# A change to a kernel

A Trainium2 kernel in raw Bass. Each change is traced through the code before it is run; then its result is given, and at the end why.

## The inputs

From the reference program:

~~~python
D_MODEL = 1024
BATCH = 1
SEQ = 512
DEPTH = 1
DEC_BATCH = 1
DEC_SEQ = 1024
PAST_LEN = 128
HEAD_DIM = 64
N_HEADS = D_MODEL // HEAD_DIM
A_HEADS = N_HEADS // 2
A_KV_HEADS = 2
A_GROUP = A_HEADS // A_KV_HEADS
A_RADIUS = 128
B_HEADS = N_HEADS - A_HEADS
B_DILATIONS = ((128, 1), (512, 4), (2048, 16))
A_WIDTH = A_HEADS * HEAD_DIM
A_KV_WIDTH = A_KV_HEADS * HEAD_DIM
B_WIDTH = B_HEADS * HEAD_DIM
MIX_WIDTH = A_WIDTH + B_WIDTH
IN_WIDTH = A_WIDTH + 2 * A_KV_WIDTH + 3 * B_WIDTH
N_EXPERTS = 16
N_GROUPS = 4
EXPERTS_PER_GROUP = N_EXPERTS // N_GROUPS
TOP_K = 2
D_EXPERT = 256
D_SHARED = 256
DEEPNORM_ALPHA = (2 * DEPTH) ** 0.25
DEEPNORM_BETA = (8 * DEPTH) ** -0.25
LN_EPS = 1e-5
RMS_EPS = 1e-6
kernel_name = "hybrid_bidir_window_dilated_moe_encoder"
_drawn_inputs = setup_inputs
def setup_inputs(seed: int = 0) -> dict:
    key = jax.random.key(seed)
    ks = jax.random.split(key, 22)
    nrm = jax.random.normal
    f32 = jnp.float32
    col_scale = jnp.concatenate([
        jnp.ones((A_WIDTH + A_KV_WIDTH,), f32),
        jnp.full((A_KV_WIDTH,), DEEPNORM_BETA, f32),
        jnp.ones((2 * B_WIDTH,), f32),
        jnp.full((B_WIDTH,), DEEPNORM_BETA, f32)])
    return {
        "x_prompt": nrm(ks[0], (BATCH, SEQ, D_MODEL), f32),
        "x_sample": nrm(ks[1], (DEC_BATCH, DEC_SEQ, D_MODEL), f32),
        "w_in": nrm(ks[2], (DEPTH, D_MODEL, IN_WIDTH), f32) * D_MODEL ** -0.5 * col_scale,
        "sink_a": nrm(ks[3], (DEPTH, A_HEADS), f32),
        "norm_a": 1.0 + 0.02 * nrm(ks[4], (DEPTH, A_WIDTH), f32),
        "norm_b": 1.0 + 0.02 * nrm(ks[5], (DEPTH, B_WIDTH), f32),
        "w_out": nrm(ks[6], (DEPTH, MIX_WIDTH, D_MODEL), f32) * MIX_WIDTH ** -0.5 * DEEPNORM_BETA,
        "ln1_g": 1.0 + 0.02 * nrm(ks[7], (DEPTH, D_MODEL), f32),
        "ln1_b": 0.02 * nrm(ks[8], (DEPTH, D_MODEL), f32),
        "w_router": nrm(ks[9], (D_MODEL, N_EXPERTS), f32) * D_MODEL ** -0.5,
        "router_bias": 0.01 * nrm(ks[10], (N_EXPERTS,), f32),
        "w_gate": nrm(ks[11], (DEPTH, N_EXPERTS, D_MODEL, D_EXPERT), f32) * D_MODEL ** -0.5,
        "w_up": nrm(ks[12], (DEPTH, N_EXPERTS, D_MODEL, D_EXPERT), f32) * D_MODEL ** -0.5,
        "w_down": nrm(ks[13], (DEPTH, N_EXPERTS, D_EXPERT, D_MODEL), f32) * D_EXPERT ** -0.5 * DEEPNORM_BETA,
        "ws_gate": nrm(ks[14], (DEPTH, D_MODEL, D_SHARED), f32) * D_MODEL ** -0.5,
        "ws_up": nrm(ks[15], (DEPTH, D_MODEL, D_SHARED), f32) * D_MODEL ** -0.5,
        "ws_down": nrm(ks[16], (DEPTH, D_SHARED, D_MODEL), f32) * D_SHARED ** -0.5 * DEEPNORM_BETA,
        "ln2_g": 1.0 + 0.02 * nrm(ks[17], (DEPTH, D_MODEL), f32),
        "ln2_b": 0.02 * nrm(ks[18], (DEPTH, D_MODEL), f32),
    }
def setup_inputs(seed=0):
    import zlib
    import numpy as np
    out = dict(_drawn_inputs(seed))
    spreads = {}
    factors = {}
    for name, (base, spread) in spreads.items():
        noise = np.random.default_rng([zlib.crc32(name.encode()), seed]).standard_normal(out[name].shape)
        drawn = base * np.exp(spread * noise) if base else spread * noise
        out[name] = __import__('jax').numpy.asarray(drawn.astype(out[name].dtype))
    for name, factor in factors.items():
        out[name] = (out[name] * factor).astype(out[name].dtype)
    return out
~~~

## The kernel

This version passes the check below. Parts that the changes do not touch are left out, as marked.

~~~python
import numpy as np
import concourse.bass as bass
from concourse import mybir
from contextlib import ExitStack
FP32 = mybir.dt.float32
FP32R = mybir.dt.float32r
I32 = mybir.dt.int32
U32 = mybir.dt.uint32
ALU = mybir.AluOpType
ACT = mybir.ActivationFunctionType
AX = mybir.AxisListType
P = 128
D = 1024
# ... lines 14 to 30 left out
LATE = TOKENS // ST - EARLY
# ... lines 32 to 35 left out
UNITS = 72
BLOCK = 8
GT = 512
PRE = 6
GROUPS = 9
LAST_GROUPS = 6
# ... lines 42 to 49 stand in the diff
    h = np.arange(1, 17, dtype=np.float32)
    slopes = np.exp2(-8.0 * h / 16).astype(np.float32)
    p = np.arange(P)[:, None]
    hd8 = np.float32(8.0)
    def table(step, ok, slope, mult=None):
        t = -slope * np.abs(step).astype(np.float32)
        if mult is not None:
# ... lines 57 to 68 left out
    row = np.zeros((P, 512), np.float32)
# ... lines 70 to 77 left out
def encoder_layer(nc, x, w_in, sink, norm_a, norm_b, w_out, ln1_g, ln1_b, w_router, router_bias,
# ... lines 79 to 86 left out
    with ctx:
        def isb(name, *shape):
            return ctx.enter_context(nc.sbuf_tensor(name, list(shape), I32))
        def cut(tensor):
            at = [0]
            def take(*dims):
                n = int(np.prod(dims))
                v = tensor[:, at[0]:at[0] + n]
                at[0] += n
                assert at[0] <= tensor.shape[1], (tensor.name, at[0])
                if len(dims) == 2:
                    v = v.rearrange("p (a b) -> p a b", b=dims[1])
                if len(dims) == 3:
                    v = v.rearrange("p (a b c) -> p a b c", b=dims[1], c=dims[2])
                return v
# ... lines 102 to 105 left out
        take, _ = cut(keep)
        cst = take(512)
        ident, tri, iota_p = cst[:, 0:128], cst[:, 128:256], cst[:, 256:384]
# ... lines 109 to 136 left out
        def plain(a):
            return a.bitcast(FP32)
        RAW = 2 * D + KD * D
        with ExitStack() as phase:
# ... lines 141 to 169 left out
            t2 = take(2, 384)
            b_work = phase.enter_context(nc.sbuf_tensor("b_work", [P, 7088], FP32))
# ... lines 172 to 178 stand in the diff
        with ExitStack() as phase:
            raw_o_t = phase.enter_context(nc.sbuf_tensor("raw_o", [P, KD * D], FP32))
# ... lines 181 to 185 left out
            with ExitStack() as part:
                part.enter_context(nc.sbuf_tensor("oT0_space", [P, OT0], FP32))
                oT0_hi, oT0_lo = split_pair(part, "oT0", D)
# ... lines 189 to 209 left out
            oT_hi, oT_lo = split_pair(phase, "oT", 2 * D)
            def om_of(t, s):
                return x1T_flat if isinstance(t, int) and t == 1 else om[s]
        GU = KD * 2 * DE
        with ExitStack() as phase:
            phase.enter_context(nc.sbuf_tensor("xg2_space", [P, RAW + 8 * D], FP32))
            xg2 = split_pair(phase, "xgT2", KD * 2 * P)
        d_work = ctx.enter_context(nc.sbuf_tensor("d_work", [P, RAW + TILES * D], FP32))
        take, _ = cut(d_work)
# ... lines 219 to 257 left out
        take, move = cut(d_work)
# ... lines 259 to 265 left out
        bank = [ctx.enter_context(nc.psum_tensor(f"bank{b}", [P, 512], FP32)) for b in range(8)]
        names = """id_loaded c_loaded x_ld0 x_ld1 xt_made xts_ready
            v_made v_ready vb_st0 vb_st1 proj_made proj_hi proj_ready dup_done dup_q ta_loaded t1_loaded t2_loaded
            v1_loaded v2_loaded qk_made biased exp_done pT_made pT_ready pv_made o_ready q_placed steps_begun steps_late zeros_ready y_zeroed
# ... lines 270 to 276 stand in the diff
            cum_need cum_made cum_read ej_ready id_need idm_made table_ready ids_col dst_col gathers_begun stores_begun g_ld late_ld
            gcol_ready ln2_loaded z_var z_eps z_rstd fin_ready out_st0 out_st1""".split()
        names += [f"acc_ld{t}" for t in range(TILES)]
        S = {n: ctx.enter_context(nc.semaphore(n)) for n in names}
# ... lines 281 to 294 left out
        for g in range(3):
# ... lines 296 to 316 left out
            for half in range(2):
                hp = slice(HD * half, HD * half + HD)
                ks = KB[:, half, s0:s0 + L].rearrange("c (g r s) -> c r g s", r=4, s=P)
                for r in range(4):
                    off = P * (1 - b)
                    q = [(Q[(3 + g) % 2][:, 0] if half else Q4)[:, part, P * r:P * r + P] for part in range(2)]
                    kinds.append((2, half, q[0], q[1], [(L // 4, ks[:, r])], L // 4, t2[:, half, off:off + L // 4],
# ... lines 324 to 330 stand in the diff
                return stage_part, sums
            return stage_part.rearrange("p (r s) -> p r s", r=4), sums.rearrange("p (s r) -> p r s", r=4)
        FIRST = [("k", 0), ("k", 1), ("k", 2), ("q", 0), ("q", 1), ("k", 0)]
        def proj_plan(ranges):
            plan = {}
            for n, (a, b) in enumerate(ranges):
# ... lines 337 to 350 stand in the diff
            return (u - UNITS, i + 1, False) if not last else None
        LATE0 = EARLY + 6
# ... lines 353 to 360 left out
        def _(sp):
# ... lines 362 to 368 left out
            def wait(sem, value):
                sp.wait_ge(S[sem], value)
                if not isinstance(value, int):
                    sp.sem_inc(S["steps_begun"], 1)
            sp.dma_start(xin[:, 0, :], x_t[0]).then_inc(x_ld[0], 16)
            sp.dma_start(ident, const[:, 0:P]).then_inc(S["id_loaded"], 16)
# ... lines 375 to 382 left out
            def load_qa(i, m):
                wait("wq_lo", 2 * m)
                load_w(QA0 + i * HD, QA0 + 256 + i * HD)
            def load_qb(i, m):
                wait("wq_lo", 2 * m)
                load_w(QB0 + i * P, QB0 + HD + i * P)
            def load_kb(i, m):
                wait("wq_lo", 2 * m)
# ... lines 391 to 418 left out
            def dup(n, what, g, slot, keys):
                wait("proj_ready", n + 1)
                cols = slice(GT * g, GT * g + GT)
                for half in range(2):
                    rows = slice(HD * half, HD * half + HD)
                    for part in range(2):
                        src = plain(stage[part][rows, :])
                        if what == "k":
                            sp.dma_start(plain(keys[HD * part:HD * part + HD, half, cols]), src)\
                              .then_inc(S["dup_done"], 16)
                        else:
                            for other in range(2):
                                sp.dma_start(plain(Q[slot][HD * other:HD * other + HD, half, part, :]), src)\
                                  .then_inc(S["dup_q"], 16)
# ... lines 433 to 463 left out
            for n in range(PRE - 1):
# ... lines 465 to 467 left out
            def store_o(b, i):
                kind, g = BLOCKS[b]
                wait("o_ready", i * 18 + 2 * b + 2)
# ... lines 471 to 473 left out
            def dup_pair(n, i):
                what, g, slot = PROJ[n]
                dup(PRE + GROUPS * i + n, what, g, slot, KB)
# ... lines 477 to 479 left out
            def pair(i, last):
                if i == 0:
                    dup(PRE - 1, "k", 0, None, KB)
                else:
                    wait("qk_made", i * UNITS + 1)
                    dup(GROUPS * i + (PRE - 1), "q", 1, 1, None)
                load_v1(i)
                load_v2(i)
                wait("qk_made", i * UNITS + 8)
                dup_pair(0, i)
# ... lines 490 to 501 stand in the diff
                    sp.dma_start(raw_o[:, 4:8, :], w_out[512:1024].rearrange("(k p) n -> p k n", p=P))\
                      .then_inc(S["wo_loaded"], 16)
                store_o(2, i)
                if not last:
                    wait("biased", i * UNITS + 24)
                    sp.dma_start(tA, tab_a[i + 1]).then_inc(S["ta_loaded"], 16)
# ... lines 508 to 515 stand in the diff
                    sp.dma_start(odt[0], od_t[0]).then_inc(od_ld[0], 16)
                    dup_pair(5, i)
                else:
                    dup_pair(4, i)
                    store_o(3, i)
                    wait("qk_made", i * UNITS + 36)
                    load_qa(i + 1, 3 * i + 5)
                    wait("qk_made", i * UNITS + 40)
                    dup_pair(5, i)
                    store_o(4, i)
                store_o(5, i)
                if last:
                    sp.wait_ge(S["dup_q"], 128 * 6 * PAIRS)
                    sp.dma_start(odt[1], od_t[1]).then_inc(od_ld[1], 16)
                    sp.wait_ge(S["merged"], 1)
                    sp.dma_start(odt[0], od_t[2]).then_inc(od_ld[0], 16)
                if not last:
                    dup_pair(6, i)
                store_o(6, i)
                if not last:
                    wait("qk_made", i * UNITS + 56)
                    dup_pair(7, i)
                store_o(7, i)
                if not last:
                    wait("qk_made", i * UNITS + 68)
                    load_qb(i + 1, 3 * i + 6)
                    wait("biased", i * UNITS + 72)
                    sp.dma_start(t1, tab_1[i + 1]).then_inc(S["t1_loaded"], 16)
                    sp.dma_start(t2, tab_2[i + 1]).then_inc(S["t2_loaded"], 16)
                if last:
                    sp.wait_ge(S["merged"], 2)
                    sp.dma_start(odt[1], od_t[3]).then_inc(od_ld[1], 16)
                if last:
                    wait("qk_made", i * UNITS + 68)
# ... lines 550 to 555 left out
            wait("o_ready", 18 * PAIRS)
            sp.wait_ge(S["pT_ready"], UNITS * PAIRS)
# ... lines 558 to 564 left out
            def c_step(t, s, ok):
                if ok(2) and not (isinstance(t, int) and t < 2):
                    sp.wait_ge(S["merged"], t + 1)
# ... lines 568 to 622 left out
            wait("wg_lo", (more * 2 + 5) * KD)
            load_raw_gu(ws_gate, ws_up)
            def load_late(n):
                wait("xgT_made", (more * 2 + (EARLY + 4 + n)) * 2)
# ... lines 627 to 632 left out
            wait("wd_lo", more * 8 + 20)
# ... lines 634 to 636 left out
            wait("wg_lo", (more * 2 + 6) * KD)
            sp.dma_start(ln2g, ln2_g.partition_broadcast(P)).then_inc(S["ln2_loaded"], 16)
            sp.dma_start(ln2b, ln2_b.partition_broadcast(P)).then_inc(S["ln2_loaded"], 16)
            for half in range(2):
                wait("y_st0" if half == 0 else "y_st1", more * 32 + 64)
# ... lines 642 to 651 left out
        def _(pe):
            def transposes(src, banks, sem):
# ... lines 654 to 656 left out
                last.then_inc(sem, 1)
# ... lines 658 to 693 left out
            def proj(w, g, k, b):
                last = three(bank[b][:], w[0][:, k * P:k * P + P], w[1][:, k * P:k * P + P],
                             xT[:, g, 0, k, :], xT[:, g, 1, k, :], k == 0, k == KD - 1)
                if k == KD - 1:
                    last.then_inc(S["proj_made"], 1)
            pe.wait_ge(S["xts_ready"], TILES)
            pe.wait_ge(S["v_ready"], TILES)
            for n in range(PRE):
                what, g = FIRST[n]
                if n in (0, 3, 5):
                    pe.wait_ge(S["wq_lo"], (2, 0, 0, 4, 0, 6)[n])
                if n >= 2:
                    pe.wait_ge(S["proj_ready"], n - 1)
# ... lines 707 to 710 left out
            def qk(u, i, last):
                kind, half, q_hi, q_lo, k, n, tab, v = kinds[u]
                if u in KEYS:
                    first, per = KEYS[u]
                    pe.wait_ge(S["dup_done"], 64 * (first + (i * 3 if u else 0)))
# ... lines 716 to 726 stand in the diff
                        o = o.rearrange("p (g s) -> p g s", s=P)
                    nc.tensor.matmul(o, q_hi, keys, start=True, stop=False)
                    end = nc.tensor.matmul(o, q_lo, keys, start=False, stop=True)
                    at += c
                end.then_inc(S["qk_made"], 1)
            def pT(u, i, last):
                kind, half, q_hi, q_lo, k, n, tab, v = kinds[u]
                pe.wait_ge(S["exp_done"], i * UNITS + u + 1)
                at = [sum(r for r, _ in v[:c]) for c in range(len(v))]
# ... lines 736 to 742 stand in the diff
                if u == 24:
                    pe.wait_ge(S["v1_loaded"], (i + 1) * 96)
                if u == 32:
                    pe.wait_ge(S["v2_loaded"], (i + 1) * 48)
                pe.wait_ge(S["pT_ready"], i * UNITS + u + 1)
                o = bank[4 + (u // 4) % 2][:, HD * (u % 4):HD * (u % 4) + HD]
                for c, (r, rows) in enumerate(v):
                    end = nc.tensor.matmul(o, probT[0:r, u % 2, P * c:P * c + P], rows,
                                           start=c == 0, stop=c == len(v) - 1)
                if u % 4 == 3:
                    end.then_inc(S["pv_made"], 1)
            def proj_steps(g, i, last):
# ... lines 755 to 762 stand in the diff
                pe.wait_ge(S["om_ready"], t + 1)
# ... lines 764 to 769 stand in the diff
                    pe.wait_ge(S["oT_lo"], 1)
                if c == 0:
                    pe.wait_ge(S["wo_lo"], 2 * k + 2)
                last = three(bank[6 + c][:], oT0_hi[:, k * P:k * P + P], oT0_lo[:, k * P:k * P + P],
                             w_o[:, k, 0, 512 * c:512 * c + 512], w_o[:, k, 1, 512 * c:512 * c + 512],
                             k == 0, k == KD - 1)
                if n == 2 * KD - 1:
# ... lines 777 to 788 stand in the diff
                        pT(*at)
                    pv(g, i)
# ... lines 791 to 796 left out
            pe.wait_ge(S["pT_ready"], UNITS * PAIRS)
            pe.wait_ge(S["wr_loaded"], 64)
            def dxt(src, half, q, n):
# ... lines 800 to 813 left out
                else:
                    pe.wait_ge(S["oT_lo"], TILES)
# ... lines 816 to 818 left out
            def op(t, s, first=False, between=None):
                pe.wait_ge(S["oT_lo"], t + 1)
# ... lines 821 to 823 left out
                if between is not None:
                    order.sort(key=lambda kc: kc[1])
                for k, c in order:
                    if between is not None and (k, c) == (0, 1):
                        between()
                    a, b = s * D + k * P, 512 * c
                    last = three(bank[c][:], oT_hi[:, a:a + P], oT_lo[:, a:a + P],
                                 w_o[:, k, 0, b:b + 512], w_o[:, k, 1, b:b + 512], k == 0, k == KD - 1)
                last.then_inc(S["op_made"], 1)
            def x1t(t, s, first=False, banks=bank[2:4]):
                pe.wait_ge(S["x1_ready"], t + 1)
                if not first:
                    pe.wait_ge(S["x1T_ready"], t)
                transposes(x1s[:, s, :], banks, S["x1T_made"])
            def rt(t, first=False):
                pe.wait_ge(S["x1T_ready"], t + 1)
# ... lines 840 to 976 left out
            end = more * 2 + (EARLY + 4 + LATE - 1)
            for half in range(2):
                ddn(end, LATE % 2, half, LATE0 + LATE - 1)
        @block.scalar
        def _(act):
            def copy(o, i):
                return nc.scalar.activation(o, i, ACT.Copy)
            def two_banks(dst, banks, sem):
                copy(dst[:, 0:4, :], banks[0][:].rearrange("p (k c) -> p k c", c=P))
                copy(dst[:, 4:8, :], banks[1][:].rearrange("p (k c) -> p k c", c=P)).then_inc(sem, 1)
# ... lines 987 to 989 left out
            def xt(t):
                act.wait_ge(S["xt_made"], t + 1)
                dst = xT[:, t // 4, 0, :, P * (t % 4):P * (t % 4) + P]
                for c in range(2):
                    last = copy(dst[:, 4 * c:4 * c + 4, :],
                                bank[2 * (t % 2) + c][:].rearrange("p (k c) -> p k c", c=P))
                last.then_inc(S["xs_hi"], 1)
            def vproj(t):
# ... lines 998 to 1000 left out
                copy(vst[:, s, 0:384], bank[4 + s][:, 0:384])
                copy(vst[:, s, 384:512], bank[6 + s][:, 0:P])
                copy(Va[:, t, :], bank[6 + s][:, P:2 * P]).then_inc(S["v_ready"], 1)
            def w_split(n, w):
                act.wait_ge(S["wraw_ld"], n * 32 + 32)
                for c in range(2):
                    copy(w[0][:, 512 * c:512 * c + 512], raw_w_t[:, 512 * c:512 * c + 512])\
# ... lines 1008 to 1010 left out
            for k in range(KD):
                act.wait_ge(S[f"wv_ld{k}"], 32)
                copy(wv_hi[:, 640 * k:640 * k + 640], raw_v[:, k, :]).then_inc(S["wv_hi"], 1)
# ... lines 1014 to 1021 left out
            def proj_high(n, b, mod4):
                act.wait_ge(S["proj_made"], n + 1)
                copy(*by_place(stage[0][:], bank[b][:], mod4)).then_inc(S["proj_hi"], 1)
            for n in range(PRE - 1):
                if n in (1, 2, 3):
                    act.wait_ge(S["dup_done"], 64 * n)
                if n == 4:
                    act.wait_ge(S["dup_q"], 128)
# ... lines 1030 to 1036 stand in the diff
                if what == "dup_q":
                    act.wait_ge(S["dup_q"], 128 * (i * 6 + first))
                else:
                    act.wait_ge(S["dup_done"], 64 * (i * 3 + first))
# ... lines 1041 to 1047 stand in the diff
                act.wait_ge(S["pv_made"], i * 18 + q + 1)
                copy(ost[q // 2 % 3][:, :, q % 2, 0:HD],
                     bank[4 + q % 2][:, 0:4 * HD].rearrange("p (t e) -> p t e", e=HD)).then_inc(S["o_ready"], 1)
            def wo_high(n):
                k, w = n // 2, slice(512 * (n % 2), 512 * (n % 2) + 512)
                if n == 0:
                    act.wait_ge(S["wo_loaded"], 96)
                nc.scalar.activation(w_o[:, k, 0, w], raw_o[:, k, w], ACT.Copy, scale=gains[:, k:k + 1])\
                  .then_inc(S["wo_hi"], 1)
# ... lines 1057 to 1063 stand in the diff
                    for n in range(LAST_GROUPS if last else GROUPS - 1):
                        if end[n] == g - 1:
                            stage_free(n, i)
                            proj_high(GROUPS * i + (PRE + n), (PROJ_BANK_LAST if last else PROJ_BANK)[n], PROJ[n][0] == "k")
# ... lines 1068 to 1079 stand in the diff
                        if g == m + 5:
                            squares(t, t % 2, x1s[:, 1, 0:512])
# ... lines 1082 to 1085 left out
            def merge_exp(t):
                act.wait_ge(S["merge_need"], t + 1)
                nc.scalar.activation(mD, mD, ACT.Exp).then_inc(S["merge_exp"], 1)
            def squares(t, s, junk=bank[7][:]):
                act.wait_ge(S["merged"], t + 1)
                for h in range(2):
                    last = nc.scalar.activation(junk, om_of(t, s)[:, 512 * h:512 * h + 512], ACT.Square,
                                                scale=512 ** -0.5, accum_out=ssq[:, s, h:h + 1])
                    if h == 0:
                        act.drain()
                last.then_inc(S["squares"], 1)
            def scaled(t, s):
                act.wait_ge(S["rms_rstd"], t + 1)
                for h in range(2):
                    last = nc.scalar.activation(om_of(t, s)[:, 512 * h:512 * h + 512], om_of(t, s)[:, 512 * h:512 * h + 512],
                                                ACT.Copy, scale=rms[:, s, h:h + 1])
                last.then_inc(S["om_ready"], 1)
            def norm(t, s):
                squares(t, s)
                scaled(t, s)
            def high(dst, at, step, banks, sem):
                view = dst[:].rearrange("p (k c) -> p k c", c=step)[:, at // step:at // step + KD,
                                                                  at % step:at % step + P]
                copy(view[:, 0:4, :], banks[0][:].rearrange("p (k c) -> p k c", c=P))
                copy(view[:, 4:8, :], banks[1][:].rearrange("p (k c) -> p k c", c=P)).then_inc(sem, 1)
            def oT_high(t, s, banks=bank[5:7], hi=oT_hi):
                act.wait_ge(S["oT_made"], t + 1)
                high(hi, s * D, P, banks, S["oT_hi"])
            def lg(t):
                act.wait_ge(S["lg_made"], t + 1)
                copy(logits[:, t, :], bank[4][:, 0:NE]).then_inc(S["lg_ready"], 1)
            def x1t(t, banks=bank[2:4]):
                act.wait_ge(S["x1T_made"], t + 1)
                two_banks(x1T, banks, S["x1T_ready"])
            def store_x1(t, s):
                act.wait_ge(S["x1_ready"], t + 1)
# ... lines 1122 to 1125 left out
            def c_step(t, s, ok, n=4):
                if ok(1):
                    oT_high(t + 1, 1 - s, bank[2:4] if n == 0 else bank[4:6] if n == 1 else bank[5:7])
                if ok(2) and n > 0:
                    merge_exp(t + 2)
# ... lines 1131 to 1170 left out
            def dn_split(q, n):
# ... lines 1172 to 1178 left out
                for c in range(4):
                    copy(wd_hi[:, 512 * c:512 * c + 512], flat[:, 512 * c:512 * c + 512]).then_inc(S["wd_hi"], 1)
# ... lines 1181 to 1196 left out
            def d_step(q, s, n):
# ... lines 1198 to 1220 left out
                if n == 0:
                    lg(TILES - 1)
                    act.wait_ge(S["lg_ready"], TILES)
                    nc.scalar.activation(score.rearrange("p t e -> p (t e)"), logits.rearrange("p t e -> p (t e)"),
                                         ACT.Exp, scale=-1.0).then_inc(S["lgexp_done"], 1)
# ... lines 1226 to 1240 left out
                copy(h_hi[:, s * 512:s * 512 + 512], hx[:, s, :]).then_inc(S["h_hi"], 1)
# ... lines 1242 to 1280 left out
        def _(dve):
# ... lines 1282 to 1288 left out
            def xt(t):
                dve.wait_ge(S["xs_hi"], t + 1)
                for c in range(2):
                    hi, lo = (xT[:, t // 4, part, 4 * c:4 * c + 4, P * (t % 4):P * (t % 4) + P] for part in range(2))
                    last = V.tensor_tensor(lo, bank[2 * (t % 2) + c][:].rearrange("p (k c) -> p k c", c=P),
                                           plain(hi), ALU.subtract)
                last.then_inc(S["xts_ready"], 1)
            def w_split(n, w):
                for c in range(2):
                    dve.wait_ge(S["wq_hi"], n * 2 + (c + 1))
                    V.tensor_tensor(w[1][:, 512 * c:512 * c + 512], raw_w_t[:, 512 * c:512 * c + 512],
                                    plain(w[0][:, 512 * c:512 * c + 512]), ALU.subtract).then_inc(S["wq_lo"], 1)
            def proj_low(n, b, mod4):
# ... lines 1302 to 1304 left out
                V.tensor_tensor(lo, sums, plain(hi), ALU.subtract).then_inc(S["proj_ready"], 1)
            xt(0)
            xt(1)
            for k in range(KD):
                dve.wait_ge(S["wv_hi"], k + 1)
                V.tensor_tensor(wv_lo[:, 640 * k:640 * k + 640], raw_v[:, k, :],
                                plain(wv_hi[:, 640 * k:640 * k + 640]), ALU.subtract).then_inc(S["wv_made"], 1)
# ... lines 1312 to 1316 left out
            for n in range(PRE - 1):
# ... lines 1318 to 1320 left out
            def bias(u, i, last):
                kind, half, q_hi, q_lo, k, n, tab, v = kinds[u]
                if u in (0, 24, 32):
                    dve.wait_ge(S[("ta_loaded", "t1_loaded", "t2_loaded")[kind]], i * 16 + 16)
                if u % BLOCK == 0:
# ... lines 1326 to 1332 stand in the diff
            def pT(u, i):
                v, n = kinds[u][7], kinds[u][5]
                dve.wait_ge(S["pT_made"], i * UNITS + u + 1)
# ... lines 1336 to 1342 left out
            def wo_low(n):
                k, w = n // 2, slice(512 * (n % 2), 512 * (n % 2) + 512)
                dve.wait_ge(S["wo_hi"], n + 1)
                V.scalar_tensor_tensor(w_o[:, k, 1, w], raw_o[:, k, w], gains[:, k:k + 1],
                                       plain(w_o[:, k, 0, w]), ALU.mult, ALU.subtract).then_inc(S["wo_lo"], 1)
# ... lines 1348 to 1358 stand in the diff
                            proj_low(GROUPS * i + (PRE + n), (PROJ_BANK_LAST if last else PROJ_BANK)[n], PROJ[n][0] == "k")
                    if g in splits(last):
                        m = splits(last)[g]
                        w_split(3 * i + (3 + m), (w_q, w_k, w_q)[m])
# ... lines 1363 to 1369 stand in the diff
                                dve.wait_ge(S["wr_loaded"], 64)
                                V.tensor_scalar(nsink, nsink, -1.0, None, ALU.mult)
# ... lines 1372 to 1378 left out
            def low(dst, hi, at, step, banks, sem):
                dv, hv = (a[:].rearrange("p (k c) -> p k c", c=step)[:, at // step:at // step + KD,
                                                                   at % step:at % step + P]
                          for a in (dst, hi))
                for c in range(2):
                    last = V.tensor_tensor(dv[:, 4 * c:4 * c + 4, :],
                                           banks[c][:].rearrange("p (k c) -> p k c", c=P),
                                           plain(hv[:, 4 * c:4 * c + 4, :]), ALU.subtract)
                last.then_inc(sem, 1)
            def oT_low(t, s, banks=bank[5:7], hi=oT_hi, lo=oT_lo):
                dve.wait_ge(S["oT_hi"], t + 1)
                low(lo, hi, s * D, P, banks, S["oT_lo"])
# ... lines 1391 to 1398 left out
            def ln1_stats(t, s):
# ... lines 1400 to 1403 left out
                V.bn_aggr(mv[:, s, :], bst.rearrange("p a b -> p (a b)")).then_inc(S["ln_var"], 1)
            def ln1_apply(t, s, n):
                dve.wait_ge(S["ln_rstd"], t + 1)
                if n is not None:
                    dve.wait_ge(x1_st[s], n)
                    dve.wait_ge(S["x1T_made"], t - 1)
                V.scalar_tensor_tensor(res, res, mv[:, s, 0:1], ln1g, ALU.subtract, ALU.mult)
                dve.drain()
                V.scalar_tensor_tensor(x1s[:, s, :], res, rstd[:, s, :], ln1b, ALU.mult, ALU.add)\
                 .then_inc(S["x1_ready"], 1)
            def heads(s):
                return odt[s].rearrange("p (k h e) -> p k h e", k=3, e=OW)
            def merge_max(t, s, n):
# ... lines 1417 to 1421 left out
                V.tensor_tensor(mD[:, 0:2, :], mM, nm[:, 0:2, :], ALU.subtract)
                V.tensor_tensor(mD[:, 2, :], mM[:, 1, :], nm[:, 2, :], ALU.subtract)
                V.tensor_tensor(mD[:, 3, :], mM[:, 0, :], nsink, ALU.subtract).then_inc(S["merge_need"], 1)
            def merge_factors(t, s):
                dve.wait_ge(S["merge_exp"], t + 1)
# ... lines 1427 to 1436 left out
            def merge_rows(t, s, parts=(0, 1, 2)):
# ... lines 1438 to 1444 left out
                if 2 in parts:
# ... lines 1446 to 1448 left out
                    V.tensor_tensor(om_of(t, s)[:, 512:1024], om_of(t, s)[:, 512:1024], junk2, ALU.add).then_inc(S["merged"], 1)
# ... lines 1450 to 1510 left out
            def h_low(q, s):
                dve.wait_ge(S["h_hi"], q + 1)
                V.tensor_tensor(h_lo[:, s * 512:s * 512 + 512], hx[:, s, :],
                                plain(h_hi[:, s * 512:s * 512 + 512]), ALU.subtract).then_inc(S["h_lo"], 1)
# ... lines 1515 to 1701 left out
            end = more * 2 + (EARLY + 4 + LATE - 1)
# ... lines 1703 to 1710 left out
        def _(pool):
            G = nc.gpsimd
# ... lines 1713 to 1716 left out
            def c_step(t, s, ok, k=None):
                if ok(2):
                    pool.wait_ge(S["squares"], t + 3)
                    rsqrt(rms[:, s, :], ssq[:, s, :], eps_rms).then_inc(S["rms_rstd"], 1)
                if ok(-1):
                    pool.wait_ge(S["ln_var"], t)
                    rsqrt(rstd[:, 1 - s, :], mv[:, 1 - s, 1:2], eps_ln).then_inc(S["ln_rstd"], 1)
                if k is not None:
                    pool.wait_ge(S["wg_hi"], k + 1)
                    w = bass.ds(k * 512, 512)
                    G.tensor_tensor(gu1[1][:, w], raw_gu.rearrange("p k f -> p (k f)")[:, w],
                                    plain(gu1[0][:, w]), ALU.subtract).then_inc(S["wg_lo"], 1)
            def place_queries(i, g, last):
                slot, u = Q[(3 + g) % 2], i * UNITS + 24 + 16 * g
                for half in range(2):
                    pool.wait_ge(S["qk_made"], u + 4 * half + 4)
                    if half == 0 and g < 2:
                        pool.wait_ge(S["wq_lo"], 2 * (3 * i + 4 + (0 if last else g + 1)))
                    if half == 1:
                        pool.wait_ge(S["q_placed"], 6 * i + 2 * g + 1)
                    for part in range(2):
                        to = (slot[:, 0] if half else Q4)[:, part, :]
                        end = G.tensor_copy(to.rearrange("c (r s) -> c r s", r=4),
                                            plain(slot[:, half, part, :]).rearrange("c (s r) -> c r s", r=4))
                    end.then_inc(S["q_placed"], 1)
# ... lines 1742 to 1798 left out
            end = more * 2 + (EARLY + 3)
# ... lines 1800 to 1832 left out
~~~

## The check

Each version is built for the chip and then run in the instruction-level simulator with its race detector on. The run must end, and the outputs must be finite and agree with the reference within bounds. A version can fail by a data race, a semaphore race, a deadlock, NaN or inf, wrong values, a read of memory that it has not written, or a refusal by the build. The simulator fills memory that was never written with NaN and refuses most reads of bytes that still belong to an earlier tile. The race detector takes semaphore waits and drains, with what follows from them, as order. Queue order serves between TensorE's matmuls and transposes, except in the row-tile case below; on another engine it does not order a compute instruction's write after an earlier compute instruction's read, whatever the distance. It also counts as data races, when nothing orders them, two engines on one PSUM bank and 32-partition quadrant, reads included; two matmuls from different row tiles of one tiling mode into one bank and quadrant; and two Pool instructions in which different Q7 cores both read or both write the same 16 partitions, the cores being counted from each operand's start partition. A wait on an engine's compute instruction covers its earlier compute instructions. Most reads of SBUF or PSUM bytes last written under another tensor's name are refused, padding included.

## Change 1, to the kernel above

~~~diff
--- before.py
+++ after.py
@@ -42,8 +42,8 @@
 WO_UNITS = (36, 37, 38, 39, 40, 41, 42, 43, 50, 51, 52, 53, 54, 55, 56, 57)
 MERGES = (46, 57, 62)
 OT_UNIT = 55
-OP_UNIT = 58
-OP_UNITS = 12
+OP_UNIT = 59
+OP_UNITS = 8
 OT0 = 10752
 BIG = 3.0e38
 def constants():
@@ -172,7 +172,7 @@
             take, _ = cut(b_work)
             V1 = take(14, P)
             V2 = take(TILES, P)
-            prob = take(2, 384)
+            prob_all = take(2 * 384)
             probT = take(2, 384)
             ost = [take(4, 2, OW) for _ in range(3)]
             zeros = take(256)
@@ -270,7 +270,7 @@
             o_st0 o_st1 o_st2 wo_loaded wr_loaded ln1_loaded
             wv_ld0 wv_ld1 wv_ld2 wv_ld3 wv_ld4 wv_ld5 wv_ld6 wv_ld7 wv_hi wv_made xs_hi wraw_ld wq_hi wq_lo wo_hi wo_lo
             od_ld0 od_ld1 xr_ld0 xr_ld1 x1_st0 x1_st1 op_made res_done oT_made oT_hi oT_lo om_ready
-            merge_need merge_exp merged squares rms_rstd ln_var ln_rstd x1_ready x1T_made x1T_ready
+            oT0_made oT0_hi oT0_lo merge_need merge_exp merged squares rms_rstd ln_var ln_rstd x1_ready x1T_made x1T_ready
             lg_made lg_ready lgexp_done
             rows_ld rows1_ld base_ld acc_st acc_copied wg_ld wd_ld wg_hi wg_lo wd_hi wd_lo xgT_made xg_hi xg_lo gx_made sg_ready
             hx_made h_hi h_lo dx_made y_read0 y_read1 y_st0 y_st1
@@ -324,7 +324,7 @@
                                   [(P, V2[:, s0 // P + r * nb + c, hp]) for c in range(nb)]))
         assert len(kinds) == UNITS
         BLOCKS = [(0, g) for g in range(3)] + [(k, g) for g in range(3) for k in (1, 2)]
-        PROJ = [("q", 2, 0), ("k", 1, None), ("q", 0, 1), ("k", 2, None), ("q", 1, 0), ("q", 2, 1),
+        PROJ = [("q", 2, 0), ("q", 0, 1), ("k", 1, None), ("k", 2, None), ("q", 1, 0), ("q", 2, 1),
                 ("k", 0, None), ("q", 0, 0), ("q", 1, 1)]
         def by_place(stage_part, sums, mod4):
             if not mod4:
@@ -337,14 +337,27 @@
                 for k in range(KD):
                     plan.setdefault(a + k * (b - a + 1) // KD, []).append((n, k))
             return plan
-        PLAN = proj_plan([(0, 5), (6, 11), (12, 17), (18, 24), (25, 31), (33, 40), (41, 51), (52, 61), (62, 71)])
-        PLAN_LAST = proj_plan([(0, 5), (6, 10), (11, 16), (17, 24), (25, 33), (35, 46)])
+        PLAN = proj_plan([(0, 6), (8, 13), (14, 18), (19, 24), (25, 31), (33, 40), (41, 51), (52, 61), (62, 71)])
+        PLAN_LAST = proj_plan([(0, 6), (8, 13), (14, 18), (19, 23), (24, 30), (32, 46)])
         def group_end(plan):
             return {n: max(s for s, ms in plan.items() if any(m[0] == n for m in ms))
                     for n in {m[0] for ms in plan.values() for m in ms}}
         def splits(last):
             end = group_end(PLAN_LAST if last else PLAN)
-            return {end[0] + 2: 0} if last else {end[0] + 2: 0, end[3] + 2: 1, end[5] + 2: 2}
+            return {end[0] + 1: 0} if last else {end[0] + 1: 0, end[3] + 2: 1, end[5] + 2: 2}
+        THREE = 34
+        def begun(g, i, last):
+            if last and g == THREE - 1:
+                steps = (2, 3)
+            else:
+                steps = (3,) if last and g >= THREE else (2,)
+            return [at for at in (unit_at(g + d, i, last) for d in steps) if at is not None]
+        def score_at(u, last, n):
+            b = (0, 1, 7)[(u - THREE) % 3] if last and u >= THREE else u % 2
+            return bank[b][:, 0:n]
+        def prob_at(u, last, n):
+            c = 256 * ((u - THREE) % 3) if last and u >= THREE else 384 * (u % 2)
+            return prob_all[:, c:c + n]
         def unit_at(u, i, last):
             if u < UNITS:
                 return u, i, last
@@ -490,12 +503,12 @@
                 store_o(0, i)
                 if not last:
                     load_kb(i + 1, 3 * i + 4)
+                wait("qk_made", i * UNITS + 16)
                 dup_pair(1, i)
                 store_o(1, i)
-                wait("qk_made", i * UNITS + 16)
                 dup_pair(2, i)
                 if last:
-                    sp.wait_ge(S["proj_made"], PRE + GROUPS * i + 3)
+                    sp.wait_ge(S["proj_made"], PRE + GROUPS * i + 2)
                     for c, part in enumerate((w_out[0:256], w_out[256:512])):
                         sp.dma_start(raw_o[HD * c:HD * c + HD, 0:4, :],
                                      part.rearrange("(i p) n -> p i n", p=HD)).then_inc(S["wo_loaded"], 16)
@@ -508,8 +521,8 @@
                 dup_pair(3, i)
                 wait("qk_made", i * UNITS + 24)
                 if last:
+                    dup_pair(4, i)
                     store_o(3, i)
-                    dup_pair(4, i)
                     store_o(4, i)
                     sp.wait_ge(o_st[0], 16 * 11 + 16)
                     sp.wait_ge(o_st[1], 16 * 11 + 16)
@@ -716,11 +729,13 @@
                 if u in QUERIES:
                     first, per = QUERIES[u]
                     pe.wait_ge(S["dup_q"], 128 * (first + i * 6))
+                if last and u == THREE + 2:
+                    pe.wait_ge(S["proj_ready"], GROUPS * i + PRE + 5)
                 if kind == 2 and u % 4 == 0:
                     pe.wait_ge(S["q_placed"], 6 * i + 2 * ((u - 32) // 16) + half + 1)
                 at = 0
                 for c, keys in k:
-                    o = bank[u % 2][:, at:at + c]
+                    o = score_at(u, last, n)[:, at:at + c]
                     if kind == 1:
                         o = o.rearrange("p (b r s) -> p b r s", r=4, s=16)
                     elif kind == 2:
@@ -736,7 +751,7 @@
                 for c in sorted(range(len(v)), key=lambda c: -v[c][0]):
                     r = v[c][0]
                     end = nc.tensor.transpose(bank[2 + u % 2][0:r, P * c:P * c + P],
-                                              prob[:, u % 2, at[c]:at[c] + r], ident)
+                                              prob_at(u, last, n)[:, at[c]:at[c] + r], ident)
                 end.then_inc(S["pT_made"], 1)
             def pv(u, i):
                 kind, half, q_hi, q_lo, k, n, tab, v = kinds[u]
@@ -755,8 +770,8 @@
                 for n, k in (PLAN_LAST if last else PLAN).get(g, []):
                     if k == 0:
                         pe.wait_ge(S["proj_ready"], GROUPS * i + (PRE + n - (n != 5)))
-                        if n in (2, 6, 7):
-                            pe.wait_ge(S["wq_lo"], i * 6 + (8, 10, 12)[(2, 6, 7).index(n)])
+                        if n in (1, 6, 7):
+                            pe.wait_ge(S["wq_lo"], i * 6 + (8, 10, 12)[(1, 6, 7).index(n)])
                     what, group, slot = PROJ[n]
                     proj(w_q if what == "q" else w_k, group, k, (PROJ_BANK_LAST if last else PROJ_BANK)[n])
             def ot(t, s, banks=bank[5:7]):
@@ -764,6 +779,11 @@
                 if t > 2:
                     pe.wait_ge(S["oT_lo"], t)
                 transposes(om_of(t, s), banks, S["oT_made"])
+            def ot_half(h, sem):
+                for c in range(4):
+                    end = nc.tensor.transpose(bank[6][:, P * c:P * c + P],
+                                              om_of(0, 0)[:, 512 * h + P * c:512 * h + P * c + P], ident)
+                end.then_inc(sem, 1)
             def op_first(n):
                 k, c = n % KD, n // KD
                 if n == 0:
@@ -777,12 +797,16 @@
                     last.then_inc(S["op_made"], 1)
             def pair(i, last):
                 for g in range(UNITS):
-                    if (at := unit_at(g + 2, i, last)) is not None:
+                    for at in begun(g, i, last):
                         qk(*at)
                     proj_steps(g, i, last)
                     if last and g == OT_UNIT:
                         pe.wait_ge(S["proj_ready"], PRE + GROUPS * i + LAST_GROUPS)
-                        ot(0, 0, bank[6:8])
+                        pe.wait_ge(S["om_ready"], 1)
+                        ot_half(0, S["oT0_made"])
+                    if last and g == OT_UNIT + 2:
+                        pe.wait_ge(S["oT0_lo"], 1)
+                        ot_half(1, S["oT_made"])
                     if last and OP_UNIT <= g < OP_UNIT + OP_UNITS:
                         op_first(g - OP_UNIT)
                     if (at := unit_at(g + 1, i, last)) is not None:
@@ -1030,7 +1054,7 @@
                 proj_high(n, FIRST_BANK[n], False)
                 if n == 2:
                     w_split(2, w_k)
-            STAGE_FREE = [("dup_q", 2), ("dup_q", 3), ("dup_done", 5), ("dup_q", 4), ("dup_done", 6),
+            STAGE_FREE = [("dup_q", 2), ("dup_q", 3), ("dup_q", 4), ("dup_done", 5), ("dup_done", 6),
                           ("dup_q", 5), ("dup_q", 6), ("dup_done", 7)]
             def stage_free(n, i):
                 what, first = STAGE_FREE[n] if i + n else ("dup_done", 4)
@@ -1041,7 +1065,7 @@
             def exps(u, i, last):
                 act.wait_ge(S["biased"], i * UNITS + u + 1)
                 n, o = kinds[u][5], ost[u // BLOCK % 3][:, u % 4, kinds[u][1], :]
-                nc.scalar.activation(prob[:, u % 2, 0:n], prob[:, u % 2, 0:n], ACT.Exp, scale=-1.0,
+                nc.scalar.activation(prob_at(u, last, n), prob_at(u, last, n), ACT.Exp, scale=-1.0,
                                      bias=o[:, HD:HD + 1], accum_out=o[:, HD + 1:HD + 2])\
                   .then_inc(S["exp_done"], 1)
             def results(q, i):
@@ -1057,7 +1081,7 @@
             def pair(i, last):
                 end = group_end(PLAN_LAST if last else PLAN)
                 for g in range(UNITS):
-                    if g == 0:
+                    if g == (0 if i else 2):
                         act.wait_ge(S["dup_done"], 64 * (i * 3 + (4 if i else 3)))
                         act.wait_ge(S["dup_q"], 128 * (i * 6 + (1 if i else 2)))
                         proj_high(GROUPS * i + PRE - 1, FIRST_BANK[PRE - 1], i == 0)
@@ -1068,12 +1092,16 @@
                     if g in splits(last):
                         m = splits(last)[g]
                         w_split(3 * i + (3 + m), (w_q, w_k, w_q)[m])
-                    if (at := unit_at(g + 2, i, last)) is not None:
+                    for at in begun(g, i, last):
                         exps(*at)
                     if last and g in WO_UNITS:
                         wo_high(WO_UNITS.index(g))
                     if last and g == OT_UNIT + 1:
-                        oT_high(0, 0, bank[6:8], oT0_hi)
+                        act.wait_ge(S["oT0_made"], 1)
+                        copy(oT0_hi[:, 0:512], bank[6][:]).then_inc(S["oT0_hi"], 1)
+                    if last and g == OT_UNIT + 3:
+                        act.wait_ge(S["oT_made"], 1)
+                        copy(oT0_hi[:, 512:1024], bank[6][:]).then_inc(S["oT_hi"], 1)
                     for t, m in enumerate(MERGES if last else ()):
                         if g == m + 1:
                             merge_exp(t)
@@ -1326,7 +1354,7 @@
                     b = u // BLOCK
                     dve.wait_ge(S[("o_st0", "o_st1", "o_st2")[b % 3]], i * 48 + (b // 3 * 16 + 16))
                 dve.wait_ge(S["qk_made"], i * UNITS + u + 1)
-                V.tensor_tensor_reduce(out=prob[:, u % 2, 0:n], in0=bank[u % 2][:, 0:n], in1=tab,
+                V.tensor_tensor_reduce(out=prob_at(u, last, n), in0=score_at(u, last, n), in1=tab,
                                        scale=-(HD ** -0.5), scalar=BIG, op0=ALU.add, op1=ALU.min,
                                        accum_out=ost[u // BLOCK % 3][:, u % 4, half, HD:HD + 1])\
                  .then_inc(S["biased"], 1)
@@ -1348,11 +1376,11 @@
             def pair(i, last):
                 end = group_end(PLAN_LAST if last else PLAN)
                 for g in range(UNITS):
-                    if (at := unit_at(g + 2, i, last)) is not None:
+                    for at in begun(g, i, last):
                         bias(*at)
                     if (at := unit_at(g + 1, i, last)) is not None:
                         pT(*at[0:2])
-                    if g == 0:
+                    if g == (0 if i else 2):
                         proj_low(GROUPS * i + PRE - 1, FIRST_BANK[PRE - 1], i == 0)
                     for n in range(LAST_GROUPS if last else GROUPS - 1):
                         if end[n] == g - 1:
@@ -1363,7 +1391,13 @@
                     if last and g in WO_UNITS:
                         wo_low(WO_UNITS.index(g))
                     if last and g == OT_UNIT + 1:
-                        oT_low(0, 0, bank[6:8], oT0_hi, oT0_lo)
+                        dve.wait_ge(S["oT0_hi"], 1)
+                        V.tensor_tensor(oT0_lo[:, 0:512], bank[6][:], plain(oT0_hi[:, 0:512]), ALU.subtract)\
+                         .then_inc(S["oT0_lo"], 1)
+                    if last and g == OT_UNIT + 3:
+                        dve.wait_ge(S["oT_hi"], 1)
+                        V.tensor_tensor(oT0_lo[:, 512:1024], bank[6][:], plain(oT0_hi[:, 512:1024]), ALU.subtract)\
+                         .then_inc(S["oT_lo"], 1)
                     for t, m in enumerate(MERGES if last else ()):
                         if g == m:
                             if t == 0:
~~~

### Trace

1. The diff, hunk by hunk.
- `OP_UNIT` 58→59, `OP_UNITS` 12→8: steps of `op_first` in the last pair.
- `prob` becomes the flat `prob_all`, the same 768 elements.
- Three new semaphores: `oT0_made`, `oT0_hi`, `oT0_lo`.
- `PROJ` entries 1 and 2 swap; new `PLAN`, `PLAN_LAST`; first split at `end[0] + 1`.
- `begun`, `score_at`, `prob_at`: in the last pair, units from 34 run three ahead, in banks 0, 1, 7 and `prob_all` slots of 256.
- SP: `qk_made` +16 moves before `dup_pair(1, i)`; `proj_made` wait +3→+2; `dup_pair(4)` before `store_o(3)` when last.
- PE: `proj_ready` wait at u = 36; `wq_lo` waits at n = 1; `ot(0, 0)` becomes two `ot_half` through bank 6.
- ACT: `STAGE_FREE` reordered; the PRE−1 evacuation at g = 2 for i = 0; two copies into `oT0_hi`.
- DVE: the same move to g = 2; two subtracts into `oT0_lo`.

2. Group ends, from `a + k*(b-a+1)//8`. PLAN: n0 at 0,0,1,2,3,4,5,6, end 6; n1 8–13; n2 14–18; n3 19–24. PLAN_LAST: ends 6, 13, 18, 23, 30; n5 spans 32 to 32+7·15//8 = 45. Evacuation runs at `end[n] + 1`.

3. The move to g = 2 for i = 0. PE step 0: `begun` gives qk(2), then n = 0, k = 0 meets `pe.wait_ge(S["proj_ready"], GROUPS * i + (PRE + n - (n != 5)))` = 5. `pT(1)` follows in step 0, `pT(2)` in step 1 and `pT(3)` in step 2, so DVE reaches `proj_low` of number 5 at g = 2 without a cycle. ACT's waits there, `dup_done` 192 and `dup_q` 256, come from dups before `pair`. Does n = 0 write the bank that number 5 still holds until g = 2? `FIRST_BANK` and `PROJ_BANK` are left out. SP's `dup(PRE - 1, "k", 0, None, KB)` waits `proj_ready` 6, now later; qk(u) for u>0 in `KEYS` needs it, and `KEYS` is left out too.

4. Counts after the swap. `dup_q` before n = 0 is 2 groups (FIRST has q0, q1; for i>0 `i*6+2` after the carried q). Then n0 q→3, n1 q→4, n2 k→`dup_done` 5, n3 k→6, n4 q→5, n5 q→6, n6 k→7. `STAGE_FREE[n]` must cover group n−1: n1 `dup_q` 3, n2 `dup_q` 4, n3 `dup_done` 5, n4 `dup_done` 6, n5 `dup_q` 5. All agree. Is a waited value shared by DMAs in flight? The Trainium skill, "DMA: Bandwidth & Descriptors", warns that a count can be filled by a later DMA. `dup_pair(1)` waits `proj_ready` for n1, which follows `stage_free(1)` at `dup_q` 3, so the q dups of n0 are complete before those of n1 are issued. A reader at value 3 cannot be met by group 4.

5. `dup_pair(1)` now writes `Q[1]`. Units 8–15 read the slot filled by "q", 1; the moved `wait("qk_made", i * UNITS + 16)` precedes the dup, so that read is over. Can qk_made 16 arrive? qk(15) is issued at step 13, before n1's last matmul. ACT's `stage_free(2)` at g = 19 needs `dup_q` 4, from n1 evacuated at g = 14; no cycle. `store_o(1)` waits `o_ready` 4 (pv of unit 15), and bias(24)'s `o_st0` wait depends on `store_o(0)`, issued earlier.

6. Weight split. `w_split(3i+3, w_q)` overwrites `w_q` at g = 7, after `proj_high` of n0 at g = 7 in the same ACT step, which waited `proj_made` for n0: PE's reads of the old `w_q` are done. On DVE `proj_low(n0)` precedes `w_split` likewise. n1 ("q", 0) waits `wq_lo` i·6+8, i.e. split number 3i+3 complete (2 increments each, 2·4 = 8 at i = 0). n2, n3 use `w_k`, replaced at `end[3] + 2`. The raw load of `load_kb(i+1, 3i+4)` waits `wq_lo` 6i+8. For last, `raw_o` loads wait `proj_made` +2: n1, now ("q", 0), has finished, as the old +3 gave for ("q", 0) at n = 2. Whether `raw_o` overlays `w_k` cannot be formed from the printed allocations; n3 read `w_k` after the old wait too, which argues it does not.

7. Three-deep pipeline. g = 32 begins unit 34; g = 33 begins 35, 36; g = 34 begins 37; g = 68 begins 71. Every unit starts once, in order, on PE, ACT, DVE. Banks: 32→0, 33→1, 34→0, 35→1, 36→7, 37→0. Bank 0 reuse: qk(37) at step 34 follows pT(34) at step 33, which waited `exp_done` 35, after bias(34). In general qk(u+3) at step u follows pT(u) at step u−1. Closed by `pe.wait_ge(S["exp_done"], ...)`.

8. `prob_all` at the switch. Unit 33 holds 384..384+n. Unit 34 writes 0..n; last reader pT(32) at step 31 precedes qk(34) at step 32. Unit 35 writes from 256, unit 36 from 512; if n exceeds 128, both overlap unit 33's range. pT(33) is at step 32, qk(35) and qk(36) at step 33; bias waits `qk_made`, and a wait on PE covers its earlier instructions. Steady state: bias(u+3) waits qk(u+3), after pT(u). Is n ≤ 256? Kind 2 has n = L//4 with L at most 1024, so 256. Kind 1's n is left out; a larger n would overlap the next slot or pass 768.

9. Bank 7. qk(36) waits `proj_ready` `GROUPS*i + PRE + 5`: n4 evacuated, at g = 31 on ACT and DVE, before step 33. n5 spans 32–45 and must sit elsewhere; `PROJ_BANK_LAST` is left out, but n5's wait is PRE+5 (`n != 5` false), which would let n5 reuse n4's bank. If that bank were 7, n5 would collide with scores from 36. The new wait is redundant with that one at step 32, so the printed lines do not settle the bank. `op_first` with n = 0..7 has c = 0 only, bank 6. `squares` in the pair passes `x1s[:, 1, 0:512]` as junk, not bank 7. The remaining `op_first` calls sit in lines 840–976, left out.

10. Bank 6 sequence. g = 55: PE waits `proj_ready` +6 and `om_ready` 1, writes bank 6, increments `oT0_made`. g = 56: ACT copies, `oT0_hi`; DVE waits it, reads bank 6, `oT0_lo`. g = 57: PE waits `oT0_lo` 1 before overwriting. g = 58: the same with `oT_made`, `oT_hi`, `oT_lo`, each incremented once as before, so later counts hold. g = 59: `op_first(0)` waits `oT_lo` 1, covering both DVE subtracts and through them both ACT copies. Layout: k-block c of half h lands at 512h+128c, as `high` placed it. Cycle check: DVE at g = 56 first runs bias(59), needing qk(59) from PE step 56, which has no new wait; PE step 57 qk(60) precedes the `oT0_lo` wait. One PSUM input per DVE instruction; legal.

11. SP order when last: `dup_pair(4)` waits n4, evacuated at g = 31, after `wait qk_made +24`, freeing `Q[0]` of units 16–23. `store_o(3)` follows; bias(48) needs it much later. No cycle.

12. Weighing. No printed line yields a fault. The riskiest new access is, if n exceeds 128, bias(35) and bias(36) writing over unit 33's `prob_all` range, closed by `dve.wait_ge(S["qk_made"], ...)` after pT(33); next is the bank 7 score write, guarded by the u = 36 wait. Open risks, a bank collision with n5 or with number 5, and the unchanged `KEYS`/`QUERIES` counts, rest on unseen lines. The forecast is a pass, with a data race the likeliest alternative.

Verdict before the run: it passes the check (chance of passing: 57 in 100).

### Result

The version passed the check. It also gave the right result on a Trainium2 chip.

## Why change 1 passed

A near version failed with a data race:

~~~text
PsumBankConflict: PSUM bank conflict (core 0): DVE READ(bank0) and the earlier PE WRITE(bank0) both use PSUM bank 0, partitions 0-31, and nothing orders them: the earlier instruction is PE instruction #3126 and engine DVE is only synchronized with PE instructions through #3112.
Prior Instruction I-4677 :  PE Matmult out=[dt.float32@bank0_set:[[512, 128], [1, 192]]] in=[dt.float32r@KB_set+1536:[[3072, 128], [16, 3], [128, 4], [1, 16]], dt.float32r@Q1_set+1536:[[2048, 128], [1, 128]]] start_tensor_calc=False stop_tensor_calc=True tile_size=(128, 128) tile_position=(0, 0)  update:S[qk_made]++1
[cut]
~~~

From that version to this one (the hunks that bear on the fault; 6 others are left out):

~~~diff
--- before.py
+++ after.py
@@ -346,16 +346,16 @@
             end = group_end(PLAN_LAST if last else PLAN)
             return {end[0] + 1: 0} if last else {end[0] + 1: 0, end[3] + 2: 1, end[5] + 2: 2}
-        AHEAD3 = 25
+        THREE = 34
         def begun(g, i, last):
-            if last and g == AHEAD3:
+            if last and g == THREE - 1:
                 steps = (2, 3)
             else:
-                steps = (3,) if last and g > AHEAD3 else (2,)
+                steps = (3,) if last and g >= THREE else (2,)
             return [at for at in (unit_at(g + d, i, last) for d in steps) if at is not None]
         def score_at(u, last, n):
-            c = 256 * (u // 2 % 2) if last and u >= 24 else 0
-            return bank[u % 2][:, c:c + n]
+            b = (0, 1, 7)[(u - THREE) % 3] if last and u >= THREE else u % 2
+            return bank[b][:, 0:n]
         def prob_at(u, last, n):
-            c = 256 * ((u - 24) % 3) if last and u >= 24 else 384 * (u % 2)
+            c = 256 * ((u - THREE) % 3) if last and u >= THREE else 384 * (u % 2)
             return prob_all[:, c:c + n]
         def unit_at(u, i, last):
@@ -730,4 +730,6 @@
                     first, per = QUERIES[u]
                     pe.wait_ge(S["dup_q"], 128 * (first + i * 6))
+                if last and u == THREE + 2:
+                    pe.wait_ge(S["proj_ready"], GROUPS * i + PRE + 5)
                 if kind == 2 and u % 4 == 0:
                     pe.wait_ge(S["q_placed"], 6 * i + 2 * ((u - 32) // 16) + half + 1)
~~~

The weak spot is the score bank once the last pair runs three units ahead. At step g, PE issues qk(g+3) after pT(g), whose `pe.wait_ge(S["exp_done"], i * UNITS + u + 1)` covers `bias` only through unit g. At the switch, units g+1 and g+2 may still be read by DVE.

The near version used `bank[u % 2][:, c:c + n]`, so g+3 shared a bank with g+1, in the other 256-column half. At g = 25 it began units 27 and 28. qk(28) writes bank 0 from column 0 while `bias(26)`, ordered only after qk(26), reads bank 0 from column 256. The write in the message fits qk(28): 192 columns into `bank0` from column 0, with `KB` at offset 1536 (its second half) and `Q1`. The line of the read is cut, but `bias(28)` waits for that write and `bias(26)` does not.

The message names the bank and partitions 0-31; the rule stands in the Trainium skill, "PSUM — Partial Sum Buffer": two engines on one bank and quadrant collide even at disjoint columns, with status 1004 and wrong reads. The near version on a chip: not run.

The passing line is `b = (0, 1, 7)[(u - THREE) % 3]`. Unit g+3 reuses the bank of unit g, which that wait has released. At the switch, unit 35 takes bank 1 after pT(33). Unit 36 takes bank 7 after `proj_ready` reaches `GROUPS * i + PRE + 5`. Before the switch, running two ahead lets two banks suffice.

The trace in hindsight. One line of step 1 is false: units 34 and 35 still begin two ahead (at g = 32 and 33), and only units from 36 run three ahead, as step 7 counts. Step 7 decided it: qk(u+3) follows pT(u) and reuses the bank of unit u. It did not state that a second live unit in one bank would collide, and step 12 ranked the `prob_all` overlap above the banks.

Steps resting on left-out lines or a guess include 3 (`FIRST_BANK`, `KEYS`), 6 (`raw_o` against `w_k`), 8 (the bound on L, kind 1's n, and whether n exceeds 128 for units 33 and 35, without which neither claimed overlap with unit 33's range exists), 9 (n5 reusing n4's bank). The pass settles, for the checker, that n5 and number 5 meet no bank conflict, that the `KEYS` and `QUERIES` counts hold, and that the 256-wide slots suffice.

To carry over. When a change deepens the lookahead of matmuls whose PSUM output another engine reads, count the units that can be live at once and check that each has its own bank or quadrant. Separate column ranges within one bank do not keep them apart.
